# A change to a kernel

A Trainium2 kernel in Tile for eight cores. Each change is traced through the code before it is run; then its result is given, and at the end why.

## The inputs

From the reference program:

~~~python
D_MODEL = 2048
BATCH = 1
SEQ = 256
DEPTH = 2
N_MIXERS = 2
N_MOBA = (DEPTH + 1) // 2
N_RET = DEPTH // 2
MOBA_HEAD_DIM = 128
MOBA_HEADS = D_MODEL // MOBA_HEAD_DIM
MOBA_BLOCK = 256
MOBA_TOPK = 3
MOBA_Q_CHUNK = 32
ROPE_THETA = 10000.0
RET_HEADS = max(4, D_MODEL // 256)
RET_QK_DIM = D_MODEL // RET_HEADS
RET_V_DIM = 2 * D_MODEL // RET_HEADS
RET_CHUNK = 256
GN_EPS = 1e-5
FFN_DIM = 256 * ((8 * D_MODEL // 3 + 255) // 256)
CONV_WIDTH = 3
LN_EPS = 1e-5
DEEPNORM_ALPHA = (2 * DEPTH) ** 0.25
DEEPNORM_BETA = (8 * DEPTH) ** -0.25
PAD_MULT = math.lcm(MOBA_BLOCK, RET_CHUNK, MOBA_Q_CHUNK)
kernel_name = "moba_retnet_convffn_deepnorm_hybrid"
_drawn_inputs = setup_float32
def setup_float32(seed: int = 0) -> dict:
    key = jax.random.key(0)
    ks = jax.random.split(key, 14)
    D, F = D_MODEL, FFN_DIM
    nrm = lambda k, shape, scale: jax.random.normal(k, shape, jnp.float32) * scale
    return {
        "x": nrm(ks[0], (BATCH, SEQ, D), 1.0),
        "moba_wqkv": nrm(ks[1], (N_MOBA, D, 3 * D), D ** -0.5),
        "moba_wo": nrm(ks[2], (N_MOBA, D, D), D ** -0.5 * DEEPNORM_BETA),
        "ret_wq": nrm(ks[3], (N_RET, D, RET_HEADS * RET_QK_DIM), D ** -0.5),
        "ret_wk": nrm(ks[4], (N_RET, D, RET_HEADS * RET_QK_DIM), D ** -0.5),
        "ret_wv": nrm(ks[5], (N_RET, D, RET_HEADS * RET_V_DIM), D ** -0.5),
        "ret_wg": nrm(ks[6], (N_RET, D, RET_HEADS * RET_V_DIM), D ** -0.5),
        "ret_wo": nrm(ks[7], (N_RET, RET_HEADS * RET_V_DIM, D),
                      (RET_HEADS * RET_V_DIM) ** -0.5 * DEEPNORM_BETA),
        "ffn_w_in": nrm(ks[8], (DEPTH, D, 2 * F), D ** -0.5),
        "ffn_conv_w": nrm(ks[9], (DEPTH, CONV_WIDTH, 2 * F), CONV_WIDTH ** -0.5),
        "ffn_conv_b": nrm(ks[10], (DEPTH, 2 * F), 0.01),
        "ffn_w_out": nrm(ks[11], (DEPTH, F, D), F ** -0.5 * DEEPNORM_BETA),
        "ln_g": 1.0 + nrm(ks[12], (DEPTH, 2, D), 0.02),
        "ln_b": nrm(ks[13], (DEPTH, 2, D), 0.02),
    }
def setup_float32(seed=0):
    import zlib
    import numpy as np
    out = dict(_drawn_inputs(seed))
    spreads = {}
    factors = {'ffn_conv_b': 8.0}
    for name, (base, spread) in spreads.items():
        noise = np.random.default_rng([zlib.crc32(name.encode()), seed]).standard_normal(out[name].shape)
        drawn = base * np.exp(spread * noise) if base else spread * noise
        out[name] = __import__('jax').numpy.asarray(drawn.astype(out[name].dtype))
    for name, factor in factors.items():
        out[name] = (out[name] * factor).astype(out[name].dtype)
    return out
def setup_inputs():
    return {k: jnp.asarray(v).astype(jnp.bfloat16) for k, v in setup_float32(0).items()}
~~~

## The kernel

This version passes the check below. Parts that the changes do not touch are left out, as marked.

~~~python
import ml_dtypes
import numpy as np
from concourse import mybir
import concourse.bass as bass
BF = mybir.dt.bfloat16
F32 = mybir.dt.float32
ACTF = mybir.ActivationFunctionType
ALU = mybir.AluOpType
AX = mybir.AxisListType
GROUPS = [list(range(8))]
D = 2048
FFN = 5632
FC = FFN // 8
ALPHA = 4.0 ** 0.25
NEG = -1.0e30
def input_shard_spec():
    s = ("core_a", "core_b", "hbm")
    return {
        "moba_wo": (None, s, None),
        "ret_wq": (None, None, s),
        "ret_wk": (None, None, s),
        "ret_wv": (None, None, s),
        "ret_wg": (None, None, s),
        "ret_wo": (None, s, None),
        "ffn_w_out": (None, s, None),
    }
def _tables():
    pos = np.arange(256, dtype=np.float32)
    invm = np.float32(10000.0) ** (-np.arange(0, 128, 2, dtype=np.float32) / np.float32(128))
    am = (pos[:, None] * invm[None, :]).astype(np.float32).T
    cm, sm = np.cos(am), np.sin(am)
    cos_m = np.concatenate([cm, cm], 0)
    sin_m = np.concatenate([-sm, sm], 0)
    invr = np.float32(10000.0) ** (-np.arange(0, 256, 2, dtype=np.float32) / np.float32(256))
    ar = (pos[:, None] * invr[None, :]).astype(np.float32).T
    rope = np.stack([cos_m, sin_m, np.cos(ar), np.sin(ar)], 1).astype(np.float32)
    i = np.arange(128)
    mask = np.where(i[None, :] <= i[:, None], 0.0, NEG).astype(np.float32)
    tok = (((i[:, None] % 32) // 8) == (np.arange(32)[None, :] // 8)).astype(np.float32) / 2048.0
    misc = np.concatenate([mask, tok], 1).astype(np.float32)
    sel = (np.arange(136)[None, :] == (i[:, None] % 16) * 8 + 7).astype(np.float32)
    ident = np.concatenate([np.eye(128), sel], 1).astype(ml_dtypes.bfloat16)
    lg = np.log1p(-np.exp2(-5.0 - np.arange(8, dtype=np.float32))).astype(np.float32)
    n = np.arange(256, dtype=np.float32)
    m = np.arange(128, dtype=np.float32)
    diff = n[None, :] - m[:, None]
    dec = np.where(diff[None] >= 0, np.exp(np.maximum(diff, 0.0)[None] * lg[:, None, None]), 0.0)
    dec = (dec / 16.0).astype(np.float32).reshape(8 * 128, 256)
    return rope, misc, dec, ident
def kernel(tc, ins, outs):
    nc = tc.nc
# ... lines 52 to 57 left out
    id_d = nc.inline_tensor(id_np)
    pid = nc.sync.partition_id()
    ppid = nc.gpsimd.partition_id()
    sync_dep = mybir.DependencyInfo(mybir.DependencyClass.Sync, mybir.DependencyReason.DATA)
    from contextlib import ExitStack
    es = ExitStack()
    with es:
        cst = es.enter_context(tc.sbuf_pool(name="cst", bufs=1))
        wp = es.enter_context(tc.sbuf_pool(name="wp", bufs=1))
        wk = es.enter_context(tc.sbuf_pool(name="wk", bufs=2))
        ex = es.enter_context(tc.sbuf_pool(name="ex", bufs=2))
        ps1 = es.enter_context(tc.psum_pool(name="ps1", bufs=3))
        ps3 = es.enter_context(tc.psum_pool(name="ps3", bufs=3))
        psm = es.enter_context(tc.psum_pool(name="psm", bufs=2))
        chain = []
        lim = [1100 * 1024]
        def load_small(dst, src, after=None):
            i = nc.gpsimd.dma_start(out=dst, in_=src)
            if after is not None:
                tc.add_manual_dep(i.ins, after.ins.name, sync_dep, reason="dma order")
        def load(dst, src):
            i = nc.sync.dma_start(out=dst, in_=src)
            size = 2
            for n in dst.shape:
                size *= n
            tot = size
            for prev, sz in reversed(chain):
                tot += sz
                if tot > lim[0]:
                    tc.add_manual_dep(i.ins, prev.ins.name, sync_dep, reason="dma throttle")
                    break
            chain.append((i, size))
            return i
        xn = [wp.tile([128, D], BF, name=f"xn{h}", tag="wo", bufs=6) for h in range(2)]
        xT = [ex.tile([128, 16, 128], BF, name=f"xT{h}", tag="b4", bufs=5) for h in range(2)]
        misc = cst.tile([128, 160], F32, name="misc")
        idsel = cst.tile([128, 264], BF, name="idsel")
        ident = idsel[:, 0:128]
        rope = cst.tile([128, 4, 256], F32, name="rope")
        dec = cst.tile([128, 256], F32, name="dec")
        nc.scalar.dma_start(out=idsel[:], in_=id_d[:])
        load(xn[0][:, 0:1024], x[0, 0:128, 0:1024])
        nc.scalar.dma_start(out=misc[:], in_=misc_d[:])
        load(xn[0][:, 1024:2048], x[0, 0:128, 1024:2048])
        def w4(name, tag="w4"):
            return wp.tile([128, 2048], BF, name=name, tag=tag, bufs=12 if tag == "w4" else 6)
        def load_cols(dst, src):
            for c0, c1 in ((0, 768), (768, 1536), (1536, 2048)):
                load(dst[:, c0:c1], src[:, c0:c1])
        def load_rows(ap, name, rows, cols, dyn=None, tag="w4"):
            per = 2048 // cols
            tiles = []
            for k0 in range(0, rows // 128, per):
                t = w4(f"{name}{k0}", tag)
                tv = t[:].rearrange("p (k c) -> p k c", k=per)
                csl = slice(0, cols) if dyn is None else bass.ds(dyn, cols)
                if per > 1:
                    hp = per // 2
                    for j in range(2):
                        r0 = (k0 + j * hp) * 128
                        load(tv[:, j * hp:(j + 1) * hp, :], ap[r0:r0 + hp * 128, csl].rearrange("(k p) c -> p k c", p=128))
                else:
                    load_cols(tv[:, 0, :], ap[k0 * 128:(k0 + 1) * 128, :])
                tiles.append(tv)
            def acc(k, c0, c1):
                return tiles[k // per][:, k % per, c0:c1]
            return acc
        wqkv = ins["moba_wqkv"][0]
# ... lines 126 to 135 left out
        for h in range(2):
            t = wk.tile([128, 256], BF, name=f"xo{h}", tag=f"lnhb{h}")
# ... lines 138 to 140 left out
        def load_ln(i, j, after=None):
            for nm in ("g", "b"):
                t = cst.tile([128, 256], BF, name=f"ln{nm}{i}{j}", tag=f"ln{nm}", bufs=4)
                src = ins["ln_" + nm][i, j, :].rearrange("(c f) -> c f", c=8).unsqueeze(0).broadcast_to([16, 8, 256])
                load_small(t[:], src, after)
                lnt[(nm, i, j)] = t
        load_ln(0, 0, gate)
        def load_conv(l, after=None):
            st = cst.tile([4, 2, FC], BF, name=f"cst{l}", tag="cstage")
            cw = ins["ffn_conv_w"][l].rearrange("q (g f) -> q g f", g=2)
            cb = ins["ffn_conv_b"][l].rearrange("(g f) -> g f", g=2)
            load_small(st[0:3, :, :], cw[:, :, bass.ds(ppid * FC, FC)], after)
            load_small(st[3:4, :, :], cb[:, bass.ds(ppid * FC, FC)].unsqueeze(0), after)
            return st
        cstage = [load_conv(0, gate), None]
        SPL = [(0, 384), (384, 704)]
        def load_ffn(l):
            wi = ins["ffn_w_in"][l]
            tiles = {}
            for ci, (c0, c1) in enumerate(SPL):
                w = c1 - c0
                for kk in range(0, 16, 4):
                    for gi in range(2):
                        t = wp.tile([128, 4, w], BF, name=f"wi{l}_{ci}_{kk}_{gi}", tag=f"wi{ci}", bufs=8)
                        for q in range(0, 4, 2):
                            r0 = (kk + q) * 128
                            load(t[:, q:q + 2, :], wi[r0:r0 + 256, bass.ds(pid * FC + gi * FFN + c0, w)].rearrange("(k p) c -> p k c", p=128))
                        tiles[(ci, kk // 4, gi)] = t
            return tiles
        def load_wout(l):
            wo = ins["ffn_w_out"][l]
            ts = {}
            for k in (0, 1, 2, 5, 3, 4):
                n = 128 if k < 5 else 64
                t = wp.tile([128, 2048], BF, name=f"wo{l}_{k}", tag="wo", bufs=6)
                load_cols(t[0:n, :], wo[k * 128:k * 128 + n, :])
                ts[k] = t
            return ts
        lim[0] = 800 * 1024
        wi0 = load_ffn(0)
        wo0 = load_wout(0)
        lim[0] = 900 * 1024
        rq = load_rows(ins["ret_wq"][0], "rq", D, 256)
        rk = load_rows(ins["ret_wk"][0], "rk", D, 256)
        rv = load_rows(ins["ret_wv"][0], "rv", D, 512)
        rg = load_rows(ins["ret_wg"][0], "rg", D, 512)
        rwo = load_rows(ins["ret_wo"][0], "ro", 512, 2048, tag="wo")
        wi1 = load_ffn(1)
        wo1 = load_wout(1)
        mask = misc[:, 0:128]
        tokm = misc[:, 128:160]
        nhalf = cst.tile([128, 1], F32, name="nhalf")
        nc.gpsimd.memset(nhalf[:], -0.5)
        ub = cst.tile([128, 11, 258], BF, name="ub")
        nc.vector.memset(ub[:, 0:2, :], 0.0)
        nc.gpsimd.memset(ub[:, 2:11, 0:2], 0.0)
        zub = ub[:].rearrange("p a b -> p (a b)")
        def warm(n):
            p = ps3.tile([128, 512], F32, name="p3")
            for _ in range(n):
                nc.tensor.matmul(p[:], zub[:, 0:128], zub[:, 0:512], start=True, stop=True)
        def conv_consts(l):
            p = psm.tile([128, 11, 4], BF, name="cps", tag="m")
            st = cstage[l]
            for gi in range(2):
                for i in range(5):
                    nc.tensor.transpose(p[:, gi * 5 + i, :], st[0:4, gi, i * 128:(i + 1) * 128], ident[0:4, 0:4])
                nc.tensor.transpose(p[gi * 64:gi * 64 + 64, 10, :], st[0:4, gi, 640:704], ident[0:4, 0:4])
            t = cst.tile([128, 11, 4], F32, name=f"cw{l}")
            nc.vector.tensor_copy(t[:], p[:])
            return t
        def make_xT(h):
            for g in range(0, 16, 8):
                p = psm.tile([128, 8, 128], BF, name="xtp", tag="m")
                for k in range(8):
                    nc.tensor.transpose(p[:, k, :], xn[h][:, (g + k) * 128:(g + k + 1) * 128], ident)
                nc.vector.tensor_copy(xT[h][:, g:g + 4, :], p[:, 0:4, :])
                nc.scalar.copy(xT[h][:, g + 4:g + 8, :], p[:, 4:8, :])
        def reduce_scatter(part):
            m = ex.tile([128, 256], BF, name="rsm")
            with tc.collective(replica_groups=GROUPS, shared_outs=[m[:]], shared_ins=[part[:]], sems=1) as cc:
                (r,) = cc.sems
                n = cc.remote_dma_broadcast_einops(
                    m[:], part[:], remote_sem=r, reduce="R (S t) (c f) -> S (t c) f", op=ALU.add,
                    sizes={"S": 8, "t": 16, "c": 8, "f": 256})
                cc.wait_inc(r, n, acquire=[m[:]], acquire_for_writing=[part[:]])
            return m
        def all_gather(src, dst, pat, sizes=None):
            with tc.collective(replica_groups=GROUPS, shared_outs=[dst], sems=1) as cc:
                (r,) = cc.sems
                n = cc.remote_dma_broadcast_einops(dst, src, remote_sem=r, repeat=pat, sizes=sizes)
                cc.wait_inc(r, n, acquire=[dst])
        def ln_gather(i, j, h, mode, box, m):
            if mode == "out":
                nd = h + 1
                pt = 128 // nd
                dst = [ex.tile([pt, 2048], BF, name="fin", tag="b4", bufs=5) for _ in range(nd)]
                pat, sizes = "R (t c) f -> S (R t) (c f)", {"R": 8, "t": 16 // nd, "c": 8, "f": 256}
            else:
                nd = 1
                dst = [ex.tile([128, 8, 256], BF, name=f"hT{h}", tag="b4", bufs=5)]
                pat, sizes = "R p f -> S p R f", None
            with tc.collective(replica_groups=GROUPS, shared_outs=[d[:] for d in dst], sems=nd) as cc:
                s = wk.tile([128, 2], F32, name="lns")
                z = wk.tile([128, 2, 32], F32, name="lnz")
                y = wk.tile([128, 256], F32, name="lny")
                nc.vector.scalar_tensor_tensor(y[:], hown[h][:], ALPHA, m[:], op0=ALU.mult, op1=ALU.add, accum_out=s[:, 0:1])
                yield
                sq = wk.tile([128, 256], BF, name="lnsq")
                nc.scalar.activation(sq[:], y[:], ACTF.Square, accum_out=s[:, 1:2])
                nc.vector.tensor_scalar(z[:, 0, :], tokm, s[:, 0:1], None, op0=ALU.mult)
                yield
                nc.vector.tensor_scalar(z[:, 1, :], tokm, s[:, 1:2], 1e-5 / 32, op0=ALU.mult, op1=ALU.add)
                zt = wk.tile([128, 2, 32], F32, name="lnzt")
                nc.vector.transpose(zt[:].rearrange("p a b -> p (a b)"), z[:].rearrange("p a b -> p (a b)"))
                rr = wk.tile([128, 2], F32, name="lnrr")
                nc.vector.tensor_reduce(rr[:], zt[:], axis=AX.X, op=ALU.add)
                yield
                v = wk.tile([128, 1], F32, name="lnv")
                nc.vector.scalar_tensor_tensor(v[:], rr[:, 0:1], rr[:, 0:1], rr[:, 1:2], op0=ALU.mult, op1=ALU.subtract)
                nc.vector.tensor_scalar(v[:], v[:], -1.0, 1e-5, op0=ALU.mult, op1=ALU.max)
                rs = wk.tile([128, 1], F32, name="lnr")
                nc.gpsimd.tensor_tensor(rs[:], v[:], nhalf[:], op=ALU.pow)
                n1 = wk.tile([128, 256], F32, name="lnn")
                nc.vector.scalar_tensor_tensor(n1[:], y[:], rr[:, 0:1], lnt[("g", i, j)][:], op0=ALU.subtract, op1=ALU.mult)
                yield
                hb = wk.tile([128, 256], BF, name="lnhb", tag=f"lnhb{h}")
                nc.vector.scalar_tensor_tensor(hb[:], n1[:], rs[:], lnt[("b", i, j)][:], op0=ALU.mult, op1=ALU.add)
                hown[h] = hb
                if mode == "out":
                    src = hb
                else:
                    yield
                    p = psm.tile([128, 2, 16, 8], BF, name="lntp", tag="m")
                    for s2 in range(2):
                        nc.tensor.transpose(p[:, s2].rearrange("p t c -> p (t c)"), hb[:, s2 * 128:(s2 + 1) * 128], ident)
                    src = wk.tile([128, 256], BF, name="lnhs")
                    if mode == "k":
                        ov = src[:].rearrange("p (c s t) -> p s t c", c=8, s=2)
                    else:
                        ov = src[:].rearrange("p (t c s) -> p s t c", c=8, s=2)
                    nc.vector.tensor_copy(ov, p[:])
                np_ = 128 // nd
                ns = [cc.remote_dma_broadcast_einops(d[:], src[q * np_:(q + 1) * np_, :], remote_sem=r, repeat=pat, sizes=sizes)
                      for q, (d, r) in enumerate(zip(dst, cc.sems))]
                for d, r, n in zip(dst, cc.sems, ns):
                    cc.wait_inc(r, n, acquire=[d[:]])
            if mode == "out":
                ov = out[0, h * 128:(h + 1) * 128, :].rearrange("(R q t) f -> q R t f", R=8, q=nd)
                for q, d in enumerate(dst):
                    nc.sync.dma_start(out=ov[q], in_=d[:])
                return
            box["hT", h] = (hT_k if mode == "k" else hT_t)(dst[0])
            yield
        def exchange(i, j, h, mode, box):
            m = reduce_scatter(box["part", h])
            yield
            yield from ln_gather(i, j, h, mode, box, m)
        def exchange_fast(i, j, h, mode, box):
            rv = [ex.tile([128, 1024], BF, name="rv", tag="rv", bufs=2) for _ in range(2)]
            with tc.collective(replica_groups=GROUPS, shared_outs=[t[:] for t in rv], sems=2) as cc:
                yield
                part = box["part", h]
                ns = []
                for q in range(2):
                    ns.append(cc.remote_dma_broadcast_einops(
                        rv[q][:], part[:, q * 1024:(q + 1) * 1024], remote_sem=cc.sems[q],
                        rearrange="R (S t) f -> S (R t) f", sizes={"R": 8, "S": 8, "t": 16}))
                    if q == 0:
                        yield
                for q in range(2):
                    cc.wait_inc(cc.sems[q], ns[q], acquire=[rv[q][:]])
            yield
            ps = psm.tile([128, 256], F32, name="rsum", tag="m")
            for c in range(8):
                nc.tensor.matmul(ps[:], idsel[:, 135 - c:263 - c], rv[c // 4][:, (c % 4) * 256:(c % 4) * 256 + 256],
                                 start=(c == 0), stop=(c == 7))
            yield from ln_gather(i, j, h, mode, box, ps)
        def hT_k(dst):
            v = dst[:].rearrange("p r (k t) -> p r k t", k=16)
            return lambda k: v[:, :, k, :]
        def hT_t(dst):
            v = dst[:].rearrange("p r (t k) -> p (r t) k", k=16)
            return lambda k: v[:, :, k]
        def out_proj(h, lhs, rhs, early, late, box, act=False):
            part = ex.tile([128, 2048], BF, name="part", tag="b4", bufs=5)
            box["part", h] = part
            ks = early + late
            ps = [ps3.tile([128, 512], F32, name="p3") for _ in range(3)]
            def mm(c, p, k):
                nc.tensor.matmul(p[:], lhs(k), rhs(k, c * 512, (c + 1) * 512), start=(k == ks[0]), stop=(k == ks[-1]))
            def evac(c, p):
                if act:
                    nc.scalar.copy(part[:, c * 512:(c + 1) * 512], p[:])
                elif c == 3:
                    nc.scalar.copy(part[:, 1536:1792], p[:, 0:256])
                    nc.vector.tensor_copy(part[:, 1792:2048], p[:, 256:512])
                elif c % 2 == 0:
                    nc.scalar.copy(part[:, c * 512:(c + 1) * 512], p[:])
                else:
                    nc.vector.tensor_copy(part[:, c * 512:(c + 1) * 512], p[:])
            for k in early:
                for c in range(3):
                    mm(c, ps[c], k)
            yield
            for k in late[:-1]:
                for c in range(3):
                    mm(c, ps[c], k)
            for c in range(3):
                mm(c, ps[c], ks[-1])
                evac(c, ps[c])
                if c:
                    yield
            p = ps1.tile([128, 512], F32, name="p3", tag="s1")
            for k in ks:
                mm(3, p, k)
            evac(3, p)
            yield
        qkT, vt, att = {}, {}, {}
        def moba_qk(h, part, j0=0, j1=32):
            acc = (aq, ak)[part]
            if j0 == 0:
                att["pq", h, part] = ps1.tile([128, 2, 128], F32, name="pqk", tag="s1")
            pq = att["pq", h, part]
            for j in range(j0, j1):
                k, ti = divmod(j, 2)
                nc.tensor.matmul(pq[:, ti, :], acc(k, ti * 128, ti * 128 + 128), xT[h][:, k, :], start=(j == 0), stop=(j == 31))
        def moba_rope(h, part):
            pq = att["pq", h, part]
            tsl = slice(h * 128, h * 128 + 128)
            cosb = rope[:, 0, tsl].unsqueeze(1).broadcast_to([128, 2, 128])
            sinb = rope[:, 1, tsl].unsqueeze(1).broadcast_to([128, 2, 128])
            sw = wk.tile([128, 2, 128], F32, name="mosw", bufs=2)
            nc.scalar.copy(sw[0:64], pq[64:128])
            nc.scalar.copy(sw[64:128], pq[0:64])
            m1 = wk.tile([128, 2, 128], F32, name="mom1", bufs=2)
            nc.vector.tensor_tensor(m1[:], pq[:], cosb, op=ALU.mult)
            nc.vector.tensor_tensor(sw[:], sw[:], sinb, op=ALU.mult)
            qk = cst.tile([128, 2, 128], BF, name=f"moqk{h}{part}")
            nc.vector.tensor_tensor(qk[:], m1[:], sw[:], op=ALU.add)
            qkT[h, part] = qk
        def moba_v(h, k0, k1):
            if k0 == 0:
                att["pv", h] = ps1.tile([128, 256], F32, name="pv", tag="s1")
            pv = att["pv", h]
            for k in range(k0, k1):
                nc.tensor.matmul(pv[:], xT[h][:, k, :], av(k, 0, 256), start=(k == 0), stop=(k == 15))
            if k1 == 16:
                t = cst.tile([128, 256], BF, name=f"mov{h}")
                nc.scalar.copy(t[:], pv[:])
                vt[h] = t
        def moba_scores(h):
            nk = h + 1
            p = psm.tile([128, 2, 2, 128], F32, name="scps", tag="m")
            for hd in range(2):
                for kb in range(nk):
                    nc.tensor.matmul(p[:, hd, kb, :], qkT[h, 0][:, hd, :], qkT[kb, 1][:, hd, :], start=True, stop=True)
            sc = wk.tile([128, 2, 2, 128], F32, name="sc", tag="t2k", bufs=2)
            mb = mask.unsqueeze(1).broadcast_to([128, 2, 128])
            if h == 1:
                nc.scalar.copy(sc[:, :, 0, :], p[:, :, 0, :])
            nc.vector.tensor_tensor(sc[:, :, h, :], p[:, :, h, :], mb, op=ALU.add)
            mx = wk.tile([128, 2], F32, name="mx")
            att["sc", h] = (sc, mx)
            nc.vector.tensor_reduce(mx[:], sc[:, :, 0:nk, :], axis=AX.XY, op=ALU.max)
            sca = 128.0 ** -0.5
            nc.vector.tensor_scalar(mx[:], mx[:], -sca, None, op0=ALU.mult)
        def moba_exp(h):
            nk = h + 1
            sca = 128.0 ** -0.5
            sc, mx = att["sc", h]
            pe = wk.tile([128, 2, 2, 128], BF, name="pexp", tag="t1k", bufs=6)
            rsum = wk.tile([128, 2], F32, name="rsum")
            for hd in range(2):
                nc.scalar.activation(pe[:, hd, 0:nk, :], sc[:, hd, 0:nk, :], ACTF.Exp, bias=mx[:, hd:hd + 1], scale=sca,
                                     accum_out=rsum[:, hd:hd + 1])
            att["pe", h] = (pe, rsum)
        def moba_norm(h):
            nk = h + 1
            pe, rsum = att["pe", h]
            nc.vector.reciprocal(rsum[:], rsum[:])
            for hd in range(2):
                nc.vector.tensor_scalar(pe[:, hd, 0:nk, :], pe[:, hd, 0:nk, :], rsum[:, hd:hd + 1], None, op0=ALU.mult)
            att["pe", h] = pe
        def moba_pt(h):
            nk = h + 1
            pt = psm.tile([128, 2, 2, 128], BF, name="ptp", tag="m")
            for hd in range(2):
                for kb in range(nk):
                    nc.tensor.transpose(pt[:, hd, kb, :], att["pe", h][:, hd, kb, :], ident)
            pts = wk.tile([128, 2, 2, 128], BF, name="pts", tag="t1k", bufs=6)
            nc.vector.tensor_copy(pts[:, :, 0:nk, :], pt[:, :, 0:nk, :])
            att["pts", h] = pts
        def moba_po(h):
            nk = h + 1
            po = psm.tile([128, 2, 128], F32, name="po", tag="m")
            for hd in range(2):
                for kb in range(nk):
                    nc.tensor.matmul(po[:, hd, :], vt[kb][:, hd * 128:(hd + 1) * 128], att["pts", h][:, hd, kb, :],
                                     start=(kb == 0), stop=(kb == nk - 1))
            oT = wk.tile([128, 2, 128], BF, name="oT")
            nc.scalar.copy(oT[:], po[:])
            att["oT", h] = oT
        def moba_out(h, box):
            oT = att["oT", h]
            return out_proj(h, lambda k: oT[:, k, :], lambda k, a, b: awo(k, a, b), [0], [1], box, act=(h == 1))
        mixw = {}
        def ffn(l, h, wi, wo, cw, box):
            hT = box["hT", h]
            t0 = 2 + h * 128
            hid = wk.tile([128, 6, 128], BF, name="hid")
            def lhs(gi, i, k):
                c0 = i * 128
                ci = 0 if c0 < 384 else 1
                c0 -= SPL[ci][0]
                n = min(128, SPL[ci][1] - SPL[ci][0] - c0)
                return wi[(ci, k // 4, gi)][:, k % 4, c0:c0 + n]
            slots = []
            for i in range(5):
                if i == 3:
                    slots.append((10, None))
                slots.append((i, 0))
                slots.append((5 + i, 1))
            c1s, c0s, gts = {}, {}, {}
            if h == 0:
                mixw[l] = wp.tile([128, 16, 128], BF, name=f"mx{l}", tag="mx", bufs=1)
            mx = mixw[l]
            def mix(kk):
                for gi in range(2):
                    nc.gpsimd.tensor_copy(mx[:, kk * 4:kk * 4 + 4, gi * 64:gi * 64 + 64], wi[(1, kk, gi)][:, :, 256:320])
            def stage1(n):
                ti, gi = slots[n]
                p = ps1.tile([128, 128], F32, name="pu", tag="s1")
                if ti < 10:
                    for k in range(16):
                        nc.tensor.matmul(p[:], lhs(gi, ti % 5, k), hT(k), start=(k == 0), stop=(k == 15))
                else:
                    for k in range(16):
                        nc.tensor.matmul(p[:], mx[:, k, :], hT(k), start=(k == 0), stop=(k == 15))
                nc.scalar.copy(ub[:, ti, t0:t0 + 128], p[:])
                c2 = wk.tile([128, 128], F32, name="c2", bufs=3)
                nc.scalar.activation(c2[:], p[:], ACTF.Identity, bias=cw[:, ti, 3:4], scale=cw[:, ti, 2:3])
                c1 = wk.tile([128, 128], F32, name="c1", bufs=4)
                nc.vector.scalar_tensor_tensor(c1[:], ub[:, ti, t0 - 1:t0 + 127], cw[:, ti, 1:2], c2[:], op0=ALU.mult, op1=ALU.add)
                c1s[n] = c1
            def last(o, ti, c1, a, b):
                nc.vector.scalar_tensor_tensor(o, ub[a:b, ti, t0 - 2:t0 + 126], cw[a:b, ti, 0:1], c1[a:b, :], op0=ALU.mult, op1=ALU.add)
            def stage2(n):
                ti, gi = slots[n]
                if ti < 10:
                    c0 = wk.tile([128, 128], BF, name="c0", bufs=5)
                    last(c0[:], ti, c1s[n], 0, 128)
                    c0s[n] = c0
                else:
                    cg = wk.tile([64, 128], BF, name="cg", bufs=1)
                    cv = wk.tile([64, 128], BF, name="cv", bufs=1)
                    last(cg[:], 10, c1s[n], 0, 64)
                    last(cv[:], 10, c1s[n], 64, 128)
                    c0s[n] = (cg, cv)
            def gelu(n):
                ti, gi = slots[n]
                if ti < 5:
                    gt = wk.tile([128, 128], BF, name="gt", bufs=3)
                    nc.scalar.activation(gt[:], c0s[n][:], ACTF.Gelu_apprx_tanh)
                    gts[ti] = gt
                elif ti == 10:
                    gt = wk.tile([64, 128], BF, name="gt2", bufs=1)
                    nc.scalar.activation(gt[:], c0s[n][0][:], ACTF.Gelu_apprx_tanh)
                    gts[ti] = gt
            def gmul(n):
                ti, gi = slots[n]
                if gi == 1:
                    nc.vector.tensor_tensor(hid[:, ti - 5, :], c0s[n][:], gts[ti - 5][:], op=ALU.mult)
                elif gi is None:
                    nc.vector.tensor_tensor(hid[0:64, 5, :], c0s[n][1][:], gts[10][:], op=ALU.mult)
# ... lines 516 to 533 left out
            def lo(k):
                return hid[:, k, :] if k < 5 else hid[0:64, 5, :]
            def ro(k, a, b):
                return wo[k][:, a:b] if k < 5 else wo[k][0:64, a:b]
            yield from out_proj(h, lo, ro, [0, 1, 2, 5], [3, 4], box)
        rst = {}
        def retention(h, box):
            hT = box["hT", h]
            pq = ps1.tile([128, 2, 2, 128], F32, name="prq", tag="s1")
# ... lines 543 to 549 left out
            m1 = wk.tile([128, 2, 2, 128], F32, name="rom1", tag="t2k", bufs=2)
            m2 = wk.tile([128, 2, 2, 128], F32, name="rom2", tag="t2k", bufs=2)
# ... lines 552 to 556 left out
            qk = cst.tile([128, 2, 2, 128], BF, name=f"rqk{h}")
            nc.vector.tensor_tensor(qk[:, :, 0, :], m1[:, :, 0, :], m2[:, :, 1, :], op=ALU.subtract)
            nc.vector.tensor_tensor(qk[:, :, 1, :], m2[:, :, 0, :], m1[:, :, 1, :], op=ALU.add)
            pv = ps1.tile([128, 512], F32, name="prv", tag="s1")
# ... lines 561 to 564 left out
            pss = psm.tile([128, 2, 128], F32, name="rss", tag="m")
# ... lines 566 to 569 left out
            sT = wk.tile([128, 2, 128], BF, name="sT")
# ... lines 571 to 575 left out
            vt = cst.tile([128, 512], BF, name=f"rvt{h}")
# ... lines 577 to 580 left out
            def gmm(e, k0, k1):
                if k0 == 0:
                    gates["p", e] = ps1.tile([128, 128], F32, name="prg", tag="s1")
                pg = gates["p", e]
                for k in range(k0, k1):
                    nc.tensor.matmul(pg[:], hT(k), rg(k, e * 128, e * 128 + 128), start=(k == 0), stop=(k == 15))
                if k1 == 16:
                    gate = wk.tile([128, 128], BF, name="gate", bufs=4)
                    nc.scalar.activation(gate[:], pg[:], ACTF.Silu)
                    gates[e] = gate
            gmm(0, 0, 16)
            yield
            py = psm.tile([128, 512], F32, name="py", tag="m")
            for mb in range(h + 1):
                nc.tensor.matmul(py[:], sT[:, mb, :], rst[mb][1][:], start=(mb == 0), stop=(mb == h))
            st = wk.tile([128, 6], F32, name="gst")
            nc.vector.bn_stats(st[:], py[:])
            mv = wk.tile([128, 2], F32, name="gmv")
            nc.vector.bn_aggr(mv[:], st[:])
            v = wk.tile([128, 1], F32, name="gv")
            nc.vector.tensor_scalar(v[:], mv[:, 1:2], 1e-5, None, op0=ALU.add)
            rs = wk.tile([128, 1], F32, name="gr")
            nc.gpsimd.tensor_tensor(rs[:], v[:], nhalf[:], op=ALU.pow)
            yn = wk.tile([128, 512], BF, name="yn", tag="t1k", bufs=6)
            nc.vector.tensor_scalar(yn[:], py[:], mv[:, 0:1], rs[:], op0=ALU.subtract, op1=ALU.mult)
            gyT = wk.tile([128, 4, 128], BF, name="gyT", tag="t1k", bufs=6)
            gys = {}
            def gmul(e):
                gy = wk.tile([128, 128], BF, name="gy", bufs=4)
                nc.vector.tensor_tensor(gy[:], yn[:, e * 128:(e + 1) * 128], gates[e][:], op=ALU.mult)
                gys[e] = gy
            def gtr(e):
                pt = psm.tile([128, 128], BF, name="gyp", tag="m")
                nc.tensor.transpose(pt[:], gys[e][:], ident)
                nc.scalar.copy(gyT[:, e, :], pt[:])
# ... lines 616 to 633 left out
        box = {}
        def steps(g, n):
            for _ in range(n):
                next(g, None)
        def weave(main, side, at, extra=None, xat=()):
            at, xat = list(at), list(xat)
            slot = 0
            for _ in main:
                while at and at[0] <= slot:
                    next(side, None)
                    at.pop(0)
                while xat and xat[0] <= slot:
                    next(extra, None)
                    xat.pop(0)
                slot += 1
            for _ in side:
                pass
        def late_loads():
            load_ln(0, 1)
            yield
            load_small(rope[:, 2:4, :], rope_d[:, 2:4, :])
            load_small(dec[:], dec_d[bass.ds(ppid * 128, 128), :])
            yield
            cstage[1] = load_conv(1)
            yield
            load_ln(1, 0)
            yield
            load_ln(1, 1)
            yield
        E = mybir.EngineType
        with tc.manual_schedule(engines={E.PE, E.Activation, E.DVE, E.Pool}):
            warm(8)
            make_xT(0)
            moba_qk(0, 0)
# ... lines 668 to 676 left out
            moba_qk(1, 1, 0, 12)
            moba_pt(0)
            moba_rope(1, 0)
            xA = exchange_fast(0, 0, 0, "k", box)
            next(xA)
            moba_qk(1, 1, 12, 32)
            moba_po(0)
            moba_rope(1, 1)
            op = moba_out(0, box)
            steps(op, 3)
            next(xA)
            steps(op, 3)
            next(xA)
            moba_scores(1)
            moba_v(1, 0, 16)
            moba_exp(1)
            moba_norm(1)
            moba_pt(1)
            moba_po(1)
            next(xA)
            op = moba_out(1, box)
            next(op)
            next(xA)
            next(op)
            next(xA)
            next(op)
            next(xA)
            steps(op, 9)
            cw0 = conv_consts(0)
            next(xA)
            next(xA, None)
            warm(8)
            next(xA, None)
            eB = exchange(0, 0, 1, "k", box)
            next(eB)
            F = [4, 5, 6, 7, 9, 11]
            weave(ffn(0, 0, wi0, wo0, cw0, box), eB, [4, 5, 6, 7, 8, 10])
            eA = exchange(0, 1, 0, "t", box)
            next(eA)
            ll = late_loads()
            weave(ffn(0, 1, wi0, wo0, cw0, box), eA, F, ll, [0, 2, 8, 11])
            eB = exchange(0, 1, 1, "t", box)
            next(eB)
            cw1 = conv_consts(1)
            R = [4, 5, 6, 7, 8, 11]
            weave(retention(0, box), eB, R, ll, [9])
            eA = exchange(1, 0, 0, "k", box)
            next(eA)
            weave(retention(1, box), eA, R)
            eB = exchange(1, 0, 1, "k", box)
            next(eB)
            weave(ffn(1, 0, wi1, wo1, cw1, box), eB, F)
            eA = exchange(1, 1, 0, "out", box)
            next(eA)
            xB = exchange_fast(1, 1, 1, "out", box)
            def both():
                yield from eA
                yield from xB
            weave(ffn(1, 1, wi1, wo1, cw1, box), both(), [4, 5, 6, 7, 9, 12, 14])
~~~

## The check

Each version is built for the chip and then run in the instruction-level simulator with its race detector on. The run must end, and the outputs must be finite and agree with the reference within bounds. A version can fail by a data race, a semaphore race, a deadlock, NaN or inf, wrong values, a read of memory that it has not written, or a refusal by the build. The simulator fills memory that was never written with NaN and refuses most reads of bytes that still belong to an earlier tile. Tile gives a tile its slot at its first write; tiles of one tag take their slots in the order in which the code first writes them, while other ready work may be reordered; a deadlock over slots is found when the kernel is built.

## Change 1, to the kernel above

~~~diff
--- before.py
+++ after.py
@@ -37,7 +37,9 @@
     i = np.arange(128)
     mask = np.where(i[None, :] <= i[:, None], 0.0, NEG).astype(np.float32)
     tok = (((i[:, None] % 32) // 8) == (np.arange(32)[None, :] // 8)).astype(np.float32) / 2048.0
-    misc = np.concatenate([mask, tok], 1).astype(np.float32)
+    blk = ((i[:, None] // 8) == (i[None, :] // 8)).astype(np.float32) / 2048.0
+    epsv = np.tile(np.array([[0.0, 1e-5 * 256, 0.0, 0.0]], np.float32), (128, 1))
+    misc = np.concatenate([mask, tok, blk, epsv], 1).astype(np.float32)
     sel = (np.arange(136)[None, :] == (i[:, None] % 16) * 8 + 7).astype(np.float32)
     ident = np.concatenate([np.eye(128), sel], 1).astype(ml_dtypes.bfloat16)
     lg = np.log1p(-np.exp2(-5.0 - np.arange(8, dtype=np.float32))).astype(np.float32)
@@ -90,7 +92,7 @@
             return i
         xn = [wp.tile([128, D], BF, name=f"xn{h}", tag="wo", bufs=6) for h in range(2)]
         xT = [ex.tile([128, 16, 128], BF, name=f"xT{h}", tag="b4", bufs=5) for h in range(2)]
-        misc = cst.tile([128, 160], F32, name="misc")
+        misc = cst.tile([128, 292], F32, name="misc")
         idsel = cst.tile([128, 264], BF, name="idsel")
         ident = idsel[:, 0:128]
         rope = cst.tile([128, 4, 256], F32, name="rope")
@@ -189,6 +191,8 @@
         wo1 = load_wout(1)
         mask = misc[:, 0:128]
         tokm = misc[:, 128:160]
+        blk = misc[:, 160:288]
+        epsv = misc[:, 288:291]
         nhalf = cst.tile([128, 1], F32, name="nhalf")
         nc.gpsimd.memset(nhalf[:], -0.5)
         ub = cst.tile([128, 11, 258], BF, name="ub")
@@ -230,37 +234,51 @@
                 (r,) = cc.sems
                 n = cc.remote_dma_broadcast_einops(dst, src, remote_sem=r, repeat=pat, sizes=sizes)
                 cc.wait_inc(r, n, acquire=[dst])
-        def ln_gather(i, j, h, mode, box, m):
+        def ln_gather(i, j, h, mode, box, m, fast=False, nxt=None):
             if mode == "out":
-                nd = h + 1
-                pt = 128 // nd
-                dst = [ex.tile([pt, 2048], BF, name="fin", tag="b4", bufs=5) for _ in range(nd)]
-                pat, sizes = "R (t c) f -> S (R t) (c f)", {"R": 8, "t": 16 // nd, "c": 8, "f": 256}
+                pts = [128] if h == 0 else [64, 32, 32]
+                dst = [ex.tile([pt, 2048], BF, name="fin", tag="b4", bufs=5) for pt in pts]
+                pat = "R (t c) f -> S (R t) (c f)"
             else:
-                nd = 1
+                pts = [128]
                 dst = [ex.tile([128, 8, 256], BF, name=f"hT{h}", tag="b4", bufs=5)]
-                pat, sizes = "R p f -> S p R f", None
-            with tc.collective(replica_groups=GROUPS, shared_outs=[d[:] for d in dst], sems=nd) as cc:
-                s = wk.tile([128, 2], F32, name="lns")
+                pat = "R p f -> S p R f"
+            nd = len(dst)
+            m2 = [] if nxt is None else [ex.tile([128, 256], BF, name="rsm")]
+            with tc.collective(replica_groups=GROUPS, shared_outs=[d[:] for d in dst + m2], sems=nd + len(m2)) as cc:
+                s = wk.tile([128, 3], F32, name="lns")
                 z = wk.tile([128, 2, 32], F32, name="lnz")
                 y = wk.tile([128, 256], F32, name="lny")
                 nc.vector.scalar_tensor_tensor(y[:], hown[h][:], ALPHA, m[:], op0=ALU.mult, op1=ALU.add, accum_out=s[:, 0:1])
                 yield
                 sq = wk.tile([128, 256], BF, name="lnsq")
                 nc.scalar.activation(sq[:], y[:], ACTF.Square, accum_out=s[:, 1:2])
-                nc.vector.tensor_scalar(z[:, 0, :], tokm, s[:, 0:1], None, op0=ALU.mult)
+                if fast:
+                    nc.vector.tensor_scalar(s[:, 2:3], s[:, 0:1], -1.0, None, op0=ALU.mult)
+                else:
+                    nc.vector.tensor_scalar(z[:, 0, :], tokm, s[:, 0:1], None, op0=ALU.mult)
                 yield
-                nc.vector.tensor_scalar(z[:, 1, :], tokm, s[:, 1:2], 1e-5 / 32, op0=ALU.mult, op1=ALU.add)
-                zt = wk.tile([128, 2, 32], F32, name="lnzt")
-                nc.vector.transpose(zt[:].rearrange("p a b -> p (a b)"), z[:].rearrange("p a b -> p (a b)"))
-                rr = wk.tile([128, 2], F32, name="lnrr")
-                nc.vector.tensor_reduce(rr[:], zt[:], axis=AX.X, op=ALU.add)
-                yield
+                rs = wk.tile([128, 1], F32, name="lnr")
                 v = wk.tile([128, 1], F32, name="lnv")
-                nc.vector.scalar_tensor_tensor(v[:], rr[:, 0:1], rr[:, 0:1], rr[:, 1:2], op0=ALU.mult, op1=ALU.subtract)
-                nc.vector.tensor_scalar(v[:], v[:], -1.0, 1e-5, op0=ALU.mult, op1=ALU.max)
-                rs = wk.tile([128, 1], F32, name="lnr")
-                nc.gpsimd.tensor_tensor(rs[:], v[:], nhalf[:], op=ALU.pow)
+                if fast:
+                    rr = psm.tile([128, 3], F32, name="lnrp", tag="m")
+                    nc.tensor.matmul(rr[:], blk, epsv, start=True, stop=False)
+                    nc.tensor.matmul(rr[:], blk, s[:], start=False, stop=True)
+                    yield
+                    mu = wk.tile([128, 1], F32, name="lnmu")
+                    nc.vector.tensor_copy(mu[:], rr[:, 0:1])
+                    nc.vector.scalar_tensor_tensor(v[:], rr[:, 2:3], mu[:], rr[:, 1:2], op0=ALU.mult, op1=ALU.add)
+                    nc.gpsimd.tensor_scalar(rs[:], v[:], 1e-5, -0.5, op0=ALU.max, op1=ALU.pow)
+                else:
+                    nc.vector.tensor_scalar(z[:, 1, :], tokm, s[:, 1:2], 1e-5 / 32, op0=ALU.mult, op1=ALU.add)
+                    zt = wk.tile([128, 2, 32], F32, name="lnzt")
+                    nc.vector.transpose(zt[:].rearrange("p a b -> p (a b)"), z[:].rearrange("p a b -> p (a b)"))
+                    rr = wk.tile([128, 2], F32, name="lnrr")
+                    nc.vector.tensor_reduce(rr[:], zt[:], axis=AX.X, op=ALU.add)
+                    yield
+                    nc.vector.scalar_tensor_tensor(v[:], rr[:, 0:1], rr[:, 0:1], rr[:, 1:2], op0=ALU.mult, op1=ALU.subtract)
+                    nc.vector.tensor_scalar(v[:], v[:], -1.0, 1e-5, op0=ALU.mult, op1=ALU.max)
+                    nc.gpsimd.tensor_tensor(rs[:], v[:], nhalf[:], op=ALU.pow)
                 n1 = wk.tile([128, 256], F32, name="lnn")
                 nc.vector.scalar_tensor_tensor(n1[:], y[:], rr[:, 0:1], lnt[("g", i, j)][:], op0=ALU.subtract, op1=ALU.mult)
                 yield
@@ -280,42 +298,60 @@
                     else:
                         ov = src[:].rearrange("p (t c s) -> p s t c", c=8, s=2)
                     nc.vector.tensor_copy(ov, p[:])
-                np_ = 128 // nd
-                ns = [cc.remote_dma_broadcast_einops(d[:], src[q * np_:(q + 1) * np_, :], remote_sem=r, repeat=pat, sizes=sizes)
-                      for q, (d, r) in enumerate(zip(dst, cc.sems))]
+                ns, p0 = [], 0
+                for d, r, pt in zip(dst, cc.sems, pts):
+                    sz = {"R": 8, "t": pt // 8, "c": 8, "f": 256} if mode == "out" else None
+                    ns.append(cc.remote_dma_broadcast_einops(d[:], src[p0:p0 + pt, :], remote_sem=r, repeat=pat, sizes=sz))
+                    p0 += pt
+                if nxt is not None:
+                    part = box["part", nxt]
+                    n2 = cc.remote_dma_broadcast_einops(
+                        m2[0][:], part[:], remote_sem=cc.sems[nd], reduce="R (S t) (c f) -> S (t c) f", op=ALU.add,
+                        sizes={"S": 8, "t": 16, "c": 8, "f": 256})
                 for d, r, n in zip(dst, cc.sems, ns):
                     cc.wait_inc(r, n, acquire=[d[:]])
+                if mode != "out":
+                    box["hT", h] = (hT_k if mode == "k" else hT_t)(dst[0])
+                if nxt is not None:
+                    yield
+                    cc.wait_inc(cc.sems[nd], n2, acquire=[m2[0][:]], acquire_for_writing=[part[:]])
+                    box["m", nxt] = m2[0]
             if mode == "out":
-                ov = out[0, h * 128:(h + 1) * 128, :].rearrange("(R q t) f -> q R t f", R=8, q=nd)
-                for q, d in enumerate(dst):
-                    nc.sync.dma_start(out=ov[q], in_=d[:])
+                ov = out[0, h * 128:(h + 1) * 128, :].rearrange("(R t) f -> R t f", R=8)
+                t0 = 0
+                for q, (d, pt) in enumerate(zip(dst, pts)):
+                    eng = nc.scalar if q == 1 else nc.sync
+                    eng.dma_start(out=ov[:, t0:t0 + pt // 8, :], in_=d[:])
+                    t0 += pt // 8
                 return
-            box["hT", h] = (hT_k if mode == "k" else hT_t)(dst[0])
-            yield
+            if nxt is None:
+                yield
         def exchange(i, j, h, mode, box):
             m = reduce_scatter(box["part", h])
             yield
             yield from ln_gather(i, j, h, mode, box, m)
-        def exchange_fast(i, j, h, mode, box):
-            rv = [ex.tile([128, 1024], BF, name="rv", tag="rv", bufs=2) for _ in range(2)]
-            with tc.collective(replica_groups=GROUPS, shared_outs=[t[:] for t in rv], sems=2) as cc:
+        def exchange_fast(i, j, h, mode, box, nxt=None):
+            cuts = [0, 1024, 1536, 2048]
+            rv = [ex.tile([128, b - a], BF, name=f"rv{q}", bufs=1) for q, (a, b) in enumerate(zip(cuts, cuts[1:]))]
+            with tc.collective(replica_groups=GROUPS, shared_outs=[t[:] for t in rv], sems=3) as cc:
                 yield
                 part = box["part", h]
                 ns = []
-                for q in range(2):
+                for q in range(3):
                     ns.append(cc.remote_dma_broadcast_einops(
-                        rv[q][:], part[:, q * 1024:(q + 1) * 1024], remote_sem=cc.sems[q],
+                        rv[q][:], part[:, cuts[q]:cuts[q + 1]], remote_sem=cc.sems[q],
                         rearrange="R (S t) f -> S (R t) f", sizes={"R": 8, "S": 8, "t": 16}))
-                    if q == 0:
+                    if q < 2:
                         yield
-                for q in range(2):
+                for q in range(3):
                     cc.wait_inc(cc.sems[q], ns[q], acquire=[rv[q][:]])
             yield
             ps = psm.tile([128, 256], F32, name="rsum", tag="m")
             for c in range(8):
-                nc.tensor.matmul(ps[:], idsel[:, 135 - c:263 - c], rv[c // 4][:, (c % 4) * 256:(c % 4) * 256 + 256],
-                                 start=(c == 0), stop=(c == 7))
-            yield from ln_gather(i, j, h, mode, box, ps)
+                q = 0 if c < 4 else (2 if c >= 6 else 1)
+                o = c * 256 - cuts[q]
+                nc.tensor.matmul(ps[:], idsel[:, 135 - c:263 - c], rv[q][:, o:o + 256], start=(c == 0), stop=(c == 7))
+            yield from ln_gather(i, j, h, mode, box, ps, fast=True, nxt=nxt)
         def hT_k(dst):
             v = dst[:].rearrange("p r (k t) -> p r k t", k=16)
             return lambda k: v[:, :, k, :]
@@ -332,9 +368,6 @@
             def evac(c, p):
                 if act:
                     nc.scalar.copy(part[:, c * 512:(c + 1) * 512], p[:])
-                elif c == 3:
-                    nc.scalar.copy(part[:, 1536:1792], p[:, 0:256])
-                    nc.vector.tensor_copy(part[:, 1792:2048], p[:, 256:512])
                 elif c % 2 == 0:
                     nc.scalar.copy(part[:, c * 512:(c + 1) * 512], p[:])
                 else:
@@ -351,10 +384,15 @@
                 evac(c, ps[c])
                 if c:
                     yield
-            p = ps1.tile([128, 512], F32, name="p3", tag="s1")
-            for k in ks:
-                mm(3, p, k)
-            evac(3, p)
+            for q in range(2):
+                p = ps1.tile([128, 256], F32, name="p3h", tag="s1")
+                c0 = 1536 + q * 256
+                for k in ks:
+                    nc.tensor.matmul(p[:], lhs(k), rhs(k, c0, c0 + 256), start=(k == ks[0]), stop=(k == ks[-1]))
+                if act or q:
+                    nc.scalar.copy(part[:, c0:c0 + 256], p[:])
+                else:
+                    nc.vector.tensor_copy(part[:, c0:c0 + 256], p[:])
             yield
         qkT, vt, att = {}, {}, {}
         def moba_qk(h, part, j0=0, j1=32):
@@ -480,7 +518,7 @@
                 nc.scalar.copy(ub[:, ti, t0:t0 + 128], p[:])
                 c2 = wk.tile([128, 128], F32, name="c2", bufs=3)
                 nc.scalar.activation(c2[:], p[:], ACTF.Identity, bias=cw[:, ti, 3:4], scale=cw[:, ti, 2:3])
-                c1 = wk.tile([128, 128], F32, name="c1", bufs=4)
+                c1 = wk.tile([128, 128], F32, name="c1", bufs=3)
                 nc.vector.scalar_tensor_tensor(c1[:], ub[:, ti, t0 - 1:t0 + 127], cw[:, ti, 1:2], c2[:], op0=ALU.mult, op1=ALU.add)
                 c1s[n] = c1
             def last(o, ti, c1, a, b):
@@ -677,40 +715,42 @@
             moba_qk(1, 1, 0, 12)
             moba_pt(0)
             moba_rope(1, 0)
-            xA = exchange_fast(0, 0, 0, "k", box)
+            xA = exchange_fast(0, 0, 0, "k", box, nxt=1)
             next(xA)
             moba_qk(1, 1, 12, 32)
             moba_po(0)
             moba_rope(1, 1)
             op = moba_out(0, box)
-            steps(op, 3)
-            next(xA)
-            steps(op, 3)
+            steps(op, 2)
+            next(xA)
+            next(op)
+            next(xA)
+            next(op)
             next(xA)
             moba_scores(1)
             moba_v(1, 0, 16)
             moba_exp(1)
             moba_norm(1)
+            warm(8)
+            next(xA)
             moba_pt(1)
+            next(xA)
             moba_po(1)
-            next(xA)
             op = moba_out(1, box)
+            next(xA)
             next(op)
             next(xA)
-            next(op)
-            next(xA)
-            next(op)
             next(xA)
             steps(op, 9)
             cw0 = conv_consts(0)
             next(xA)
-            next(xA, None)
             warm(8)
-            next(xA, None)
-            eB = exchange(0, 0, 1, "k", box)
-            next(eB)
+            def chained():
+                yield from xA
+                yield from ln_gather(0, 0, 1, "k", box, box["m", 1])
+            eB = chained()
             F = [4, 5, 6, 7, 9, 11]
-            weave(ffn(0, 0, wi0, wo0, cw0, box), eB, [4, 5, 6, 7, 8, 10])
+            weave(ffn(0, 0, wi0, wo0, cw0, box), eB, [3, 4, 5, 6, 7, 8])
             eA = exchange(0, 1, 0, "t", box)
             next(eA)
             ll = late_loads()
~~~

### Trace

1. The hunks, in order.
- `_tables`: `misc` grows from 160 to 292 columns (mask 128, tok 32, `blk` 128, `epsv` 4). The tile `misc` follows, and `blk`/`epsv` are views 160:288 and 288:291.
- `ln_gather`: new `fast` branch through a PSUM tile `lnrp` (pool psm, tag "m", 2 slots). `lns` goes to 3 columns and `lnmu` is new. The output is split 64/32/32. With `nxt`, a receive tile `rsm`, one more semaphore and a second send of `part` join the gather's collective.
- `exchange_fast`: three receive tiles rv0..rv2 and three semaphores.
- `out_proj`: the last 512 columns become two 256-wide PSUM tiles in tag "s1".
- `c1`: 4 slots become 3.
- Driver: `exchange(0, 0, 1, ...)` goes away; `xA` with `nxt=1` and `chained()` replace it.

2. Constants. `blk` holds 1/2048 where i//8 matches. Row 1 of the first product is 8 × (1e-5 × 256)/2048 = 1e-5. The second product adds mean, E[y²] and -mean, since `s` is [sum, sumsq, -sum]. All three columns of `s` are written before the matmul: accum_out twice, then `s[:, 2:3]`. The pair `start=True, stop=False` / `start=False, stop=True` over the same 3 columns accumulates. `v` becomes E[y²] + eps - mean². The algebra holds. The variance clamp and `pow` run on GpSimd from `v` in SBUF, with no PSUM operand.

3. Operands of the `v` line: `scalar_tensor_tensor(v[:], rr[:, 2:3], mu[:], rr[:, 1:2], ...)`. `rr` is a psm tile, so in0 and in1 are both tensor inputs from PSUM; only `mu` was copied to SBUF. Is that legal? The Trainium skill's PSUM page says that a VectorE instruction may take at most one tensor input from PSUM, and that a second one reads as zeros with no error. On silicon `v` would be -mean², clamped to 1e-5, and `rs` about 316: wrong values. Whether the simulator or the builder models this is not settled by the code. The `n1` line reads `rr[:, 0:1]` as a pointer scalar only, which the same page exempts. This stays an open fault.

4. The three-way receive. cuts are 0, 1024, 1536, 2048. For c=0, q=0 and o=0; c=4, q=1 and o=0; c=5, q=1 and o=256; c=6, q=2 and o=0; c=7, o=256 of a 512-wide tile. Bytes per partition are 2048+1024+1024, equal to the former two slots of 2048. The second `exchange_fast` comes long after the first has consumed its tiles.

5. Is each slice of `part` written before its send for h=0? `out_proj` yields after early, after c=1, after c=2, and at the end. `steps(op, 2)` has evacuated columns 0:1024 and the next `next(xA)` sends them. `next(op)` writes 1024:1536, then q=1 is sent. `next(op)` writes both 256-column halves, then q=2 is sent. The order matches the reads.

6. Output split. p0 runs 0, 64, 96; t is 8, 4, 4. For pt=64, `"R (t c) f -> S (R t) (c f)"` fills 8×8 = 64 rows, and `ov[:, t0:t0+8, :]` takes tokens 0..7 of each 16; then 8..11 and 12..15. For h=0 there is one piece of 128. Covered without overlap.

7. PSUM slots along the new driver: tag "m" is written in the order rsum, ptp, po, lnrp, cps, lntp. rsum is read by `y` in the same step as its matmuls; ptp and po are evacuated in their own functions; lnrp is last read by `n1` in the following `xA` step, before `conv_consts` and `lntp` write. No tile there waits on a later reader behind it. The `s1` halves in `out_proj` are each evacuated at once.

8. `c1` with 3 slots: it is alive from `stage1(n)` to `stage2(n)`. The lag between them sits in left-out lines, so it is not decided here. Space: `misc` adds 528 bytes and `c1` gives back 512, so growth is small.

9. The chained exchange, counted by resumes of `xA`. Resume 5 runs the rsum matmuls and enters `ln_gather`, which executes `with tc.collective(... shared_outs=[d[:] for d in dst + m2], sems=nd + len(m2))`. At that point `moba_out(1, box)` has not been created, so half 1's `part` tile does not exist. Resumes 6 to 9 follow; `steps(op, 9)` finishes `part` for h=1; resume 10 issues the hT broadcast and then the `reduce=` transfer of `part`. `box["m", 1]` is evaluated after `xA` ends, so that name is set in time. Locally, `part` is complete before the send.

10. Is `part` complete on the other cores? The removed path was `reduce_scatter`, with `shared_outs=[m[:]], shared_ins=[part[:]]`, entered after `part` was written. The new collective has no `shared_ins`. Compare the push in `exchange_fast`: its source `part` is in no `shared_ins` and has no `acquire_for_writing`. The reduce alone carries both. `acquire_for_writing=[part[:]]` after the arrival wait means that until then other cores may still read this core's `part`.

11. Does the reduce therefore pull? Pattern `"R (S t) (c f) -> S (t c) f"` with ADD sums eight cores' rows into one unzeroed `rsm`. Eight separate accumulating pushes into one buffer would lose additions: the Trainium skill's DMA page says that an accumulate landing between another's read and write is lost. A single transfer at the receiver, reading eight sources, fits the code. Seven of its sources are remote `part` tiles.

12. What then orders core Y's evacuation into `part` before core X's read? The collective was entered at resume 5, before Y's `moba_out(1)` wrote anything. The waits on the rv semaphores concern half 0's data. The wait on the hT semaphore comes after the reduce is issued: `ns.append(...)`, then `n2 = ...`, and only then `cc.wait_inc(r, n, ...)`. X's own writes order only X's part. No printed wait covers Y's `scalar.copy` into `part[:, c0:c0 + 256]`. The removed `shared_ins` was the only carrier.

13. Weighing. The strongest finding is the cross-core read of `part` with no ready signal, met at the first exchange and present whatever the timing; the race detector is the place where it would show, though a builder check on the missing `shared_ins` is possible. The two PSUM inputs of `v` come next, as wrong values if modelled. The `c1` lag is undecided. The forecast is a data race on `part`, with moderate confidence because the collective's internals are inferred from its call sites.

Verdict before the run: it fails with a data race (chance of passing: 36 in 100).

### Result

The version was refused by the build.

~~~text
AssertionError: tensor_scalar on nc.gpsimd: op0=max and op1=pow must each be one of bypass, add, subtract, mult, max, min, is_equal, is_gt, is_ge, is_le, is_lt, the Pool engine's TENSOR_SCALAR op set (neuron-cc: NCC_IXCG966 "Instruction engine check failed (Pool)"; a bit-vector op pair is a Vector-engine-only form there, NCC_IBIR766). not_equal and the bit-vector ops run on nc.vector.tensor_scalar; divide, pow, mod and abs_max on neither engine's tensor_scalar
~~~

## Trying a fix

The message refuses `tensor_scalar on nc.gpsimd` with `op0=max and op1=pow`: each operation must be in the Pool set, which lists max but not pow, and it says that neither engine's `tensor_scalar` takes pow. The line is `nc.gpsimd.tensor_scalar(rs[:], v[:], 1e-5, -0.5, op0=ALU.max, op1=ALU.pow)`, which the change put into the fast branch; step 2 passed it after asking only where `v` lies. The old branch clamps with a `tensor_scalar` on `nc.vector` and raises `v` to `nhalf` with `nc.gpsimd.tensor_tensor`, a form the passing kernel builds. A repair must supply both steps in accepted forms. No other printed `tensor_scalar` uses pow. Separately, step 3's two PSUM inputs in the preceding line need a copy of all of `rr`, since the second reads as zeros.

~~~diff
--- before.py
+++ after.py
@@ -266,8 +266,9 @@
                     nc.tensor.matmul(rr[:], blk, s[:], start=False, stop=True)
                     yield
-                    mu = wk.tile([128, 1], F32, name="lnmu")
-                    nc.vector.tensor_copy(mu[:], rr[:, 0:1])
-                    nc.vector.scalar_tensor_tensor(v[:], rr[:, 2:3], mu[:], rr[:, 1:2], op0=ALU.mult, op1=ALU.add)
-                    nc.gpsimd.tensor_scalar(rs[:], v[:], 1e-5, -0.5, op0=ALU.max, op1=ALU.pow)
+                    mu = wk.tile([128, 3], F32, name="lnmu")
+                    nc.vector.tensor_copy(mu[:], rr[:])
+                    nc.vector.scalar_tensor_tensor(v[:], mu[:, 2:3], mu[:, 0:1], mu[:, 1:2], op0=ALU.mult, op1=ALU.add)
+                    nc.vector.tensor_scalar(v[:], v[:], 1e-5, None, op0=ALU.max)
+                    nc.gpsimd.tensor_tensor(rs[:], v[:], nhalf[:], op=ALU.pow)
                 else:
                     nc.vector.tensor_scalar(z[:, 1, :], tokm, s[:, 1:2], 1e-5 / 32, op0=ALU.mult, op1=ALU.add)
~~~

The clamp and the power now use forms that the passing kernel already builds, and the variance line takes both tensor inputs from SBUF. The copy adds two fp32 columns to `lnmu`, so space hardly moves. The larger risk was hidden by the refusal: the `reduce=` pull of half 1's `part` runs in a collective without `shared_ins`, entered before that tile exists, which can end in a refusal or a data race. The lag of `c1` on three slots is also open. Chance of passing: 30 in 100.

The patched version was refused by the build.

~~~text
AssertionError: tc.collective: part_758 is read by peers but is not a declared shared_ins AP
~~~

### A second try, on top of the first

The first try's cause held: the `pow` refusal is gone, and a fault that it hid now shows. The assertion says that `part_758` is read by peers but is not a declared `shared_ins` AP. The change moved half 1's `reduce=` broadcast into the gather's collective. Such a broadcast is a read: each core pulls its slice from all eight `part` tiles. That collective lists only `dst + m2` in `shared_outs` and no `shared_ins`. It is entered at resume 5, before `moba_out(1, box)` creates the tile, while the transfer is issued at resume 10, after `steps(op, 9)`. The source must be declared at an entry that follows its evacuation. `reduce_scatter` supplies that, so `ln_gather` now calls it straight after the hT collective, still within the chained exchange. The other printed `reduce=`, inside `reduce_scatter`, already declares its source.

~~~diff
--- before.py
+++ after.py
@@ -245,6 +245,5 @@
                 pat = "R p f -> S p R f"
             nd = len(dst)
-            m2 = [] if nxt is None else [ex.tile([128, 256], BF, name="rsm")]
-            with tc.collective(replica_groups=GROUPS, shared_outs=[d[:] for d in dst + m2], sems=nd + len(m2)) as cc:
+            with tc.collective(replica_groups=GROUPS, shared_outs=[d[:] for d in dst], sems=nd) as cc:
                 s = wk.tile([128, 3], F32, name="lns")
                 z = wk.tile([128, 2, 32], F32, name="lnz")
@@ -305,17 +304,6 @@
                     ns.append(cc.remote_dma_broadcast_einops(d[:], src[p0:p0 + pt, :], remote_sem=r, repeat=pat, sizes=sz))
                     p0 += pt
-                if nxt is not None:
-                    part = box["part", nxt]
-                    n2 = cc.remote_dma_broadcast_einops(
-                        m2[0][:], part[:], remote_sem=cc.sems[nd], reduce="R (S t) (c f) -> S (t c) f", op=ALU.add,
-                        sizes={"S": 8, "t": 16, "c": 8, "f": 256})
                 for d, r, n in zip(dst, cc.sems, ns):
                     cc.wait_inc(r, n, acquire=[d[:]])
-                if mode != "out":
-                    box["hT", h] = (hT_k if mode == "k" else hT_t)(dst[0])
-                if nxt is not None:
-                    yield
-                    cc.wait_inc(cc.sems[nd], n2, acquire=[m2[0][:]], acquire_for_writing=[part[:]])
-                    box["m", nxt] = m2[0]
             if mode == "out":
                 ov = out[0, h * 128:(h + 1) * 128, :].rearrange("(R t) f -> R t f", R=8)
@@ -326,6 +314,8 @@
                     t0 += pt // 8
                 return
-            if nxt is None:
-                yield
+            box["hT", h] = (hT_k if mode == "k" else hT_t)(dst[0])
+            if nxt is not None:
+                box["m", nxt] = reduce_scatter(box["part", nxt])
+            yield
         def exchange(i, j, h, mode, box):
             m = reduce_scatter(box["part", h])
~~~

Half 1's `part` is now declared in `shared_ins` by a collective entered after its last evacuation, as in the passing kernel, so both the assertion and the unordered peer read should go. The final `yield` keeps the resume counts, and `box["m", 1]` is set before `chained()` reads it. One more collective entry follows the hT gather in the same order on every core. Still open are the `c1` lag on three slots, in left-out lines, and the precision of the fast branch. Chance of passing: 72 in 100.

The patched version passed the check.

The run confirms that both refusals are gone. It does not test the PSUM copy or the split of the collective alone, and the patched version was not run on a chip. The patch cures both faults. It gives up the change's shared collective for the hT gather and the pull. "The source must be declared at an entry that follows its evacuation" says more than the message: that asks only for the declaration. The first try also says more than the rule where it asks for "a copy of all of `rr`": it is enough that one of the two tensor inputs of the variance line comes from SBUF.

## Why change 1 failed

The message itself gives the rule for the Pool engine: an op is legal only within the set of its instruction form. Before the change the clamp ran on `nc.vector` and the power went through `tensor_tensor` with `nhalf`.

The second rule concerns a source that peers read: the collective that issues the read has to declare it in `shared_ins`. `reduce_scatter` protected these lines before the change, as it declared `part` and was entered after `part` was complete.

On a chip. The build refuses this version, so no program exists and nothing reaches a chip.

The trace in hindsight. Step 2 went wrong. It says "The variance clamp and `pow` run on GpSimd from `v` in SBUF, with no PSUM operand." It checked the operand's memory and assumed that the op was legal in that instruction. The `else` branch a few lines below keeps `pow` in `tensor_tensor`, and the diff moves it into a different form. Two smaller slips changed nothing: in step 2 the value 1e-5 stands in column 1 of the first product, in every row, and not in "Row 1"; and step 1 calls the `reduce=` transfer a "second send of `part`", though each receiver reads it from its peers.

Steps 9 to 11 found the second fault: a pull of `part` in a collective that does not declare it. The build stopped at the Pool instruction first, so the first run could not show it. Step 13 forecast a data race and named a builder check on the missing `shared_ins` as possible; once the Pool instruction was mended, that check is what the build reported. Step 12 treats the place of `cc.wait_inc` as significant, but by default that call executes nothing.

The two PSUM inputs of step 3 stayed an open fault. The build had only traced that line before it refused the next one, and no run gave its values. The patched version reads both from an SBUF copy.

To carry over. When a change moves an ALU op into another instruction form, such as `pow` from `tensor_tensor` to `tensor_scalar`, check that op against the op set of that form on its engine as well as the operands' memory; by the message, `pow` in `tensor_scalar` would be refused on `nc.vector` too. When it moves a `reduce=` transfer into another collective, check that the collective declares the source in `shared_ins`.
